# A change to a kernel

A Trainium2 kernel in Tile. Each change is traced through the code before it is run; then its result is given, and at the end why.

## The inputs

From the reference program:

~~~python
D_MODEL = 1024
BATCH = 1
SEQ = 256
DEPTH = 2
HEAD_DIM = 64
A_HEADS = 8
A_KV = 2
B_HEADS = 8
B_KV = 2
C_HEADS = 16
D_FF = 2816
GRID_W = 64
Q_BLOCK = 128
WINDOW = 128
NA_KH = 8
NA_KW = 16
ROPE_THETA = 10000.0
EPS = 1e-6
EVEN_IN = (A_HEADS + 2 * A_KV + B_HEADS + 2 * B_KV) * HEAD_DIM
EVEN_OUT = (A_HEADS + B_HEADS) * HEAD_DIM
ODD_IN = 3 * C_HEADS * HEAD_DIM
ODD_OUT = C_HEADS * HEAD_DIM
NEG_INF = -1e30
DEPTH_2 = 1
N_ATTN_HEADS = 8
ATTN_HEAD_DIM = 64
ATTN_WIDTH = N_ATTN_HEADS * ATTN_HEAD_DIM
N_REC_HEADS = 4
REC_HEAD_DIM = 128
REC_WIDTH = N_REC_HEADS * REC_HEAD_DIM
D_MIX = ATTN_WIDTH + REC_WIDTH
IN_COLS = 3 * ATTN_WIDTH + N_ATTN_HEADS + 4 * REC_WIDTH
CONV_WIDTH = 3
FOX_BLOCK = 128
HGRN_CHUNK = 64
LN_EPS = 1e-5
RMS_EPS = 1e-6
DEEPNORM_ALPHA = (2.0 * DEPTH_2) ** 0.25
DEEPNORM_BETA = (8.0 * DEPTH_2) ** -0.25
_drawn_inputs = setup_inputs
def setup_inputs(seed=0):
    out = dict(first_inputs(seed))
    for name, value in second_inputs(seed + 1).items():
        if name != "x":
            out[name + "_2"] = value
    return out
def setup_inputs(seed=0):
    import zlib
    import numpy as np
    out = dict(_drawn_inputs(seed))
    spreads = {}
    factors = {'a_q_norm': 6.509,
     'a_k_norm': 7.196,
     'b_sink': 8.0,
     'c_rel_bias': 3.087,
     'fox_f_bias_2': 4.666,
     'fox_norm_g_2': 3.433,
     'hgrn_norm_g_2': 6.089,
     'ln_mix_b_2': 2.846,
     'conv_b_2': 8.0,
     'ln_ffn_b_2': 2.737}
    for name, (base, spread) in spreads.items():
        noise = np.random.default_rng([zlib.crc32(name.encode()), seed]).standard_normal(out[name].shape)
        drawn = base * np.exp(spread * noise) if base else spread * noise
        out[name] = __import__('jax').numpy.asarray(drawn.astype(out[name].dtype))
    for name, factor in factors.items():
        out[name] = (out[name] * factor).astype(out[name].dtype)
    return out
~~~

## The kernel

This version passes the check below. Parts that the changes do not touch are left out, as marked.

~~~python
from contextlib import ExitStack
import numpy as np
import concourse.bass as bass
import concourse.tile as tile
from concourse import mybir
from concourse.masks import make_identity
F32 = mybir.dt.float32
F32R = mybir.dt.float32r
AF = mybir.ActivationFunctionType
ALU = mybir.AluOpType
AX = mybir.AxisListType
P = 128
T = 256
D = 1024
DFF = 2816
KD = D // P
KF = DFF // P
BLK = 1024
NSLOT = 22
LOOK = 6
NWB = 5
NRAW = 5
NC1 = 14
NC2 = 7
WARM = 18
NDEF = 6
DEF_STEPS = [0, 0, 0, 1, 1, 1, 0, None, 1] + [i for i in range(2, NDEF) for _ in range(4)]
ORD = ["q0", "va", "q1", "k2", "q2", "k3", "q3", "sg"]
COLS = ["ffn1_norm0", "mix_norm0", "ffn2_norm0", "ffn1_norm1", "mix_norm1", "ffn2_norm1",
        "final_norm", "ln_emb_g", "ln_emb_b", "fox_g", "hgrn_g", "ln_mix_g", "ln_mix_b",
        "conv0", "conv1", "conv2", "convb"]
COLW = [8] * 9 + [4, 4, 8, 8] + [44] * 4
COLO = {n: int(sum(COLW[:i])) for i, n in enumerate(COLS)}
NCOL = int(sum(COLW))
def _wt(w, c0):
    return w[:, c0:c0 + P].reshape(KD, P, P).transpose(1, 0, 2).reshape(1, P, BLK)
def _ws(w):
    n = w.shape[1]
    assert n == 512
    k = w.shape[0] // P
    return w.reshape(k // 2, 2, P, n).transpose(0, 2, 1, 3).reshape(k // 2, P, BLK)
def _wd(w):
    k, m = w.shape[0] // P, w.shape[1] // P
    t = w.reshape(k, P, m, P).transpose(2, 0, 1, 3).reshape(m * k // 8, 8, P, P)
    return t.transpose(0, 2, 1, 3).reshape(m * k // 8, P, BLK)
def _wo(w):
    h = w.shape[0] // 2
    return np.concatenate([_wd(w[:h]), _wd(w[h:])])
def _ffn_blocks(wg, wu, wd):
    out = []
    for i in range(KF):
        out += [_wt(wg, i * P), _wt(wu, i * P)]
    out.append(_wd(wd))
    return np.concatenate(out)
def stage_blocks(stage, a):
# ... lines 56 to 72 left out
    if stage == "mix2":
# ... lines 74 to 79 left out
        for d in ORD:
            if len(d) == 2 and d[1].isdigit():
                out.append(_wt(w, (qa if d[0] == "q" else ka) + int(d[1]) * P))
            else:
                c = {"va": va, "sg": gr}[d]
                out.append(_ws(w[:, c:c + 512]))
        wo = a["w_o_2"][0]
        return np.concatenate(out + [_wd(wo[:512, :768]), _wd(wo[512:, :768]), _wd(wo[:, 768:])])
    if stage == "ffn2":
        w, wd = a["w_up_2"][0], a["w_down_2"][0]
        out = []
        for i in range(KF):
            out += [_wt(w, i * P), _wt(w, DFF + i * P)]
        t = np.concatenate([wd[:, c:c + 256].reshape(KF, P, 256) for c in (512, 768)])
        t = t.reshape(KF // 2, 4, P, 256).transpose(0, 2, 1, 3).reshape(KF // 2, P, BLK)
        return np.concatenate(out + [_ws(wd[:, :512]), t])
    raise KeyError(stage)
HORD = [0, 4, 1, 5, 2, 6, 3, 7]
ON_POOL = {"mix1": (0, 32, 4)}
STAGE_NBLK = {"ffn10": 66, "ffn20": 66, "ffn11": 66, "ffn21": 66, "mix0": 20, "mix1": 32, "mix2": 36, "ffn2": 66}
def _rope_tables():
    f = np.float32
    def cs(pos, dim):
        inv = (f(10000.0) ** (-np.arange(0, dim, 2, dtype=f) / f(dim))).astype(f)
        ang = (pos.astype(f)[:, None] * inv[None, :]).astype(f)
        return np.cos(ang).astype(f), np.sin(ang).astype(f)
# ... lines 106 to 115 left out
def _band_mask():
    q, k = np.arange(T)[:, None], np.arange(T)[None, :]
    m = np.where(np.abs(q - k) <= 128, 0.0, -1e30).astype(np.float32)
    return np.ascontiguousarray(m.reshape(2, P, T).transpose(1, 0, 2)).reshape(P, 512)
def mix0_inputs(a):
    sw = np.concatenate([np.arange(16, 32), np.arange(16), np.arange(48, 64), np.arange(32, 48)])
    g = [a["a_q_norm"][0], a["a_q_norm"][0][sw], a["a_k_norm"][0], a["a_k_norm"][0][sw]]
    g = np.concatenate(g + [a["b_sink"][0][HORD]])
    return {"m0tab": np.concatenate([_rope_tables(), _band_mask()], 1),
            "m0row": np.ascontiguousarray(np.broadcast_to(g, (P, g.size)))}
def col_inputs(a):
    c = lambda v: v.reshape(-1, P).T
    return np.ascontiguousarray(np.concatenate([
        c(a["ffn1_norm"][0]), c(a["mix_norm"][0]), c(a["ffn2_norm"][0]),
        c(a["ffn1_norm"][1]), c(a["mix_norm"][1]), c(a["ffn2_norm"][1]),
        c(a["final_norm"]), c(a["ln_emb_g_2"]), c(a["ln_emb_b_2"]),
        c(a["fox_norm_g_2"][0]), c(a["hgrn_norm_g_2"][0]),
        c(a["ln_mix_g_2"][0]), c(a["ln_mix_b_2"][0]),
        c(a["conv_w_2"][0, 0]), c(a["conv_w_2"][0, 1]), c(a["conv_w_2"][0, 2]),
        c(a["conv_b_2"][0])], axis=1))
def mix1_inputs(a):
    q, k = np.arange(T)[:, None], np.arange(T)[None, :]
    cs = np.clip(q % 64 - 8, 0, 48)
    inside = (k % 64 >= cs) & (k % 64 < cs + 16)
    ri = k // 64 - q // 64 + 7
    ci = np.clip(k % 64 - q % 64 + 15, 0, 30)
    b = np.where(inside, a["c_rel_bias"][0][:, ri, ci], np.float32(-1e30)).reshape(KD, 2, 2, P, T)
    return {"m1bias": np.ascontiguousarray(b.transpose(0, 3, 1, 2, 4)).reshape(KD, P, BLK)}
LEVELS = [64, 32, 16, 8, 4, 2, 1]
# ... lines 145 to 160 left out
def ffn2_inputs(a):
    return {"f2g": np.ascontiguousarray(a["ln_ffn_g_2"].reshape(1, D)),
            "f2b": np.ascontiguousarray(a["ln_ffn_b_2"].reshape(1, D))}
def host_arrays(a, stages):
    w = np.concatenate([stage_blocks(s, a) for s in stages])
    x = a["x"].reshape(T, KD, P).transpose(2, 1, 0)
    return {"wst": w, "xT": np.ascontiguousarray(x), "cols": col_inputs(a), **mix0_inputs(a), **mix1_inputs(a),
            **mix2_inputs(a), **ffn2_inputs(a)}
class K:
    def __init__(self, tc, ctx, aps, stages):
        self.tc, self.nc, self.aps, self.ctx = tc, tc.nc, aps, ctx
        pool = lambda n, b, **k: ctx.enter_context(tc.tile_pool(name=n, bufs=b, **k))
        self.cp = pool("const", 1)
        self.wp = pool("wp", 1)
# ... lines 175 to 180 left out
        self.raw, self.ready = {}, {}
        self.start = {s: sum(STAGE_NBLK[r] for r in stages[:i]) for i, s in enumerate(stages)}
        self.next_unit = self.next_prep = self.cur = 0
        self.n6 = 5
        self.look, self.behind = LOOK, None
    def slot(self, name, dt=F32):
        t = self.sp.tile([P, BLK], dt, tag="slot", name=name, bufs=NSLOT)
        return t
    def tmp(self, tag, n, bufs=2, dt=F32):
        if n == T:
            return self.tp.tile([P, T], dt, tag="c1", name=tag, bufs=NC1)
        if n == 2 * T:
            return self.tp.tile([P, 2 * T], dt, tag="c2", name=tag, bufs=NC2)
        return self.tp.tile([P, n], dt, tag=tag, name=tag, bufs=bufs)
    def mm_ps(self):
        return self.pp.tile([P, 512], F32, tag="mm", name="mm", bufs=4)
    def six_ps(self):
        self.n6 = (self.n6 + 1) % 6
        return self.sc_ps() if self.n6 >= 4 else self.mm_ps()
    def sc_ps(self):
        return self.pp.tile([P, 512], F32, tag="sc", name="sc", bufs=2)
    def aux_ps(self):
        return self.pp.tile([P, 512], F32, tag="tr", name="aux", bufs=2)
    def load_unit(self, parts=1):
        if self.next_unit >= self.nblk:
            return
        u = self.next_unit
        self.next_unit += 1
        r = self.wp.tile([P, BLK], F32, tag="raw", name="raw", bufs=NRAW)
        n = BLK // parts
        for c in range(0, BLK, n):
            self.nc.sync.dma_start(out=r[:, c:c + n], in_=self.aps["wst"][u][:, c:c + n])
        self.raw[u] = r
    def load_part(self, i):
        if i == 0:
            self.raw[0] = self.wp.tile([P, BLK], F32, tag="raw", name="raw", bufs=NRAW)
            self.next_unit += 1
        c = slice(i * BLK // 2, (i + 1) * BLK // 2)
        self.nc.sync.dma_start(out=self.raw[0][:, c], in_=self.aps["wst"][0][:, c])
    def load_late(self, out, src):
        with self.tc.issue_after(self.first_norm.ins):
            self.nc.gpsimd.dma_start(out=out, in_=src)
    def on_pool(self, b):
        for s, (p0, p1, m) in ON_POOL.items():
            n = b - self.start[s]
            if p0 <= n < p1 and n % m == 0:
                return True
        return False
    def prep_parts(self, parts):
# ... lines 230 to 232 left out
        wh = self.wp.tile([P, BLK], F32R, tag="wh", name="wh", bufs=NWB)
        wl = self.wp.tile([P, BLK], F32R, tag="wl", name="wl", bufs=NWB)
# ... lines 235 to 242 left out
    def prep(self, parts=1):
# ... lines 244 to 248 left out
        wh = self.wp.tile([P, BLK], F32R, tag="wh", name="wh", bufs=NWB)
        wl = self.wp.tile([P, BLK], F32R, tag="wl", name="wl", bufs=NWB)
# ... lines 251 to 258 left out
    def block(self):
        b = self.cur
        self.cur += 1
        with ExitStack() as st:
            for i in self.behind or ():
                st.enter_context(self.tc.issue_after(i.ins))
            while self.next_prep < min(self.nblk, b + self.look):
                self.prep()
        return self.ready.pop(b)
    def mm2(self, ps, wh, wl, x2, first, last):
        mm = self.nc.tensor.matmul
        if first:
            mm(ps, wh, x2, start=True, stop=False)
        mm(ps[:, :T], wl, x2[:, :T], start=False, stop=False, skip_group_check=True)
        if not first:
            mm(ps, wh, x2, start=False, stop=last)
    def mm3(self, ps, wh, wl, xh, xl, first, last):
        mm = self.nc.tensor.matmul
        mm(ps, wh, xh, start=first, stop=False)
        mm(ps, wh, xl, start=False, stop=False)
        mm(ps, wl, xh, start=False, stop=last)
    def proj_t(self, ps):
        wh, wl = self.block()
        for k in range(KD):
            s = slice(k * P, (k + 1) * P)
            if ps.shape[1] == 2 * T:
                self.mm2(ps, wh[:, s], wl[:, s], self.x2(k), k == 0, k == KD - 1)
            else:
                self.mm3(ps, wh[:, s], wl[:, s], self.xh(k), self.xl(k), k == 0, k == KD - 1)
    def proj_n(self, ps, after=None):
        for kb in range(KD // 2):
            wh, wl = self.block()
            for kk in range(2):
                k = 2 * kb + kk
                c = slice(kk * 512, (kk + 1) * 512)
                for tt in range(2):
                    s = slice(tt * P, (tt + 1) * P)
                    xh, xl = self.xh(k)[:, s], self.xl(k)[:, s]
                    self.mm3n(ps[tt], xh, xl, wh[:, c], wl[:, c], k == 0, k == KD - 1)
            if kb == 0 and after is not None:
                after()
            yield
    def mm3n(self, ps, xh, xl, wh, wl, first, last):
        mm = self.nc.tensor.matmul
        mm(ps, xh, wh, start=first, stop=False)
        mm(ps, xh, wl, start=False, stop=False)
        mm(ps, xl, wh, start=False, stop=last)
    @staticmethod
    def hi(t, k):
        return t[k // 2][:, (k % 2) * 2 * T:(k % 2) * 2 * T + T]
    @staticmethod
    def lo(t, k):
        return t[k // 2][:, (k % 2) * 2 * T + T:(k % 2 + 1) * 2 * T]
    @staticmethod
    def both(t, k):
        return t[k // 2][:, (k % 2) * 2 * T:(k % 2 + 1) * 2 * T]
    def xh(self, k):
        return self.hi(self.xs, k)
    def xl(self, k):
        return self.lo(self.xs, k)
    def x2(self, k):
        return self.both(self.xs, k)
    def x(self, k):
        return self.xt[:, k * T:(k + 1) * T]
    def col(self, n, j):
        o = COLO[n] + j
        return self.cols[:, o:o + 1]
    def setup(self):
        nc = self.nc
        self.xt = self.cp.tile([P, KD * T], F32, name="xt")
        self.cols = self.cp.tile([P, NCOL], F32, name="cols")
        nc.scalar.dma_start(out=self.cols[:, :COLW[0]], in_=self.aps["cols"][:, :COLW[0]])
        nc.scalar.preload_act_table_set("natural_log_exp_and_others")
        self.ones = self.cp.tile([P, P], F32, name="ones")
# ... lines 333 to 346 left out
        self.ident = self.cp.tile([P, P], F32, name="ident")
        make_identity(nc, self.ident)
        self.eye = {1.0: self.ident}
        self.eps = self.cp.tile([P, 3], F32, name="eps")
# ... lines 351 to 353 left out
    def norm_begin(self):
        self.xs = [self.slot(f"xs{i}", F32R) for i in range(KD // 2)]
    def norm_tile(self, j, gain):
        self.norm_split(j, gain)
        self.norm_sum(j)
    def norm_split(self, j, gain):
        nc = self.nc
        g = self.col(gain, j)
        a = nc.scalar.activation(self.xh(j), self.x(j), AF.Copy, scale=g)
        v = nc.vector.scalar_tensor_tensor(out=self.xl(j), in0=self.x(j), scalar=g,
                                           in1=self.xh(j).bitcast(F32), op0=ALU.mult, op1=ALU.subtract)
        self.last_split = a, v
    def norm_sum_first(self):
        nc = self.nc
        for j in range(KD):
            sq = self.tmp("sq", T)
            with self.tc.issue_after(self.last_split[0].ins):
                nc.scalar.activation(sq, self.x(j), AF.Square)
            if j:
                acc = self.tmp("acc", T)
                with self.tc.issue_after(self.last_split[1].ins):
                    e = nc.gpsimd if j == KD - 1 else nc.vector
                    self.last_acc = e.tensor_tensor(out=acc, in0=sq, in1=self.acc, op=ALU.add)
                if j < KD - 1:
                    self.early = self.last_acc
                self.acc = acc
            else:
                self.acc = sq
        self.first_norm = self.last_acc
    def norm_sum(self, j):
        nc = self.nc
        sq = self.tmp("sq", T)
        nc.gpsimd.tensor_tensor(out=sq, in0=self.x(j), in1=self.x(j), op=ALU.mult)
        if j:
            acc = self.tmp("acc", T)
            self.last_acc = nc.gpsimd.tensor_tensor(out=acc, in0=sq, in1=self.acc, op=ALU.add)
            self.acc = acc
        else:
            self.acc = sq
    def stat_cols(self, maps):
        ps = self.aux_ps()
        n = len(maps)
        for tt in range(2):
            for i, a in enumerate(maps):
                self.nc.tensor.matmul(ps[:, tt * n + i:tt * n + i + 1], a[:, tt * P:(tt + 1) * P],
                                      self.ones[:, 0:1], start=True, stop=True)
        return ps[:, :2 * n]
    def rsqrt(self, ss, scale, out, eps=0):
        nc = self.nc
        n = out.shape[1]
        y, u, t = [self.tmp(f"nw{i}", 16, 3)[:, :n] for i in range(3)]
        nc.scalar.activation(u, ss, AF.Identity, scale=scale, bias=self.eps[:, eps:eps + 1])
        nc.scalar.activation(y, u, AF.Ln)
        nc.scalar.activation(y, y, AF.Exp, scale=-0.5)
        nc.gpsimd.tensor_tensor(out=t, in0=y, in1=y, op=ALU.mult)
        nc.gpsimd.tensor_tensor(out=t, in0=t, in1=u, op=ALU.mult)
        nc.gpsimd.tensor_scalar(out=t, in0=t, scalar1=-0.5, scalar2=1.5, op0=ALU.mult, op1=ALU.add)
        nc.gpsimd.tensor_tensor(out=out, in0=t, in1=y, op=ALU.mult)
        return out
    def bcast_in(self, cols, sign=(1.0,)):
        dg = self.tmp("dg", len(cols) * T)
        for i, c in enumerate(cols):
            for tt in range(2):
                o = i * T + tt * P
                self.nc.scalar.activation(dg[:, o:o + P], self.eye[sign[i]], AF.Copy, scale=c[:, tt:tt + 1])
        return dg
    def bcast_out(self, dg, name):
        n = dg.shape[1]
        ps = self.aux_ps()
        self.nc.tensor.matmul(ps[:, :n], self.ones, dg, start=True, stop=True)
        out = self.tmp(name, n)
        self.nc.scalar.activation(out, ps[:, :n], AF.Copy)
        return out
    def bcast(self, cols, name):
        return self.bcast_out(self.bcast_in(cols), name)
    def norm_end(self, bcast=True):
        ss = self.stat_cols([self.acc])
        self.rcol = self.rsqrt(ss, 1.0 / D, self.tmp("rc", 2, 2))
        if bcast:
            self.rb = self.bcast([self.rcol], "rb")
    def norm_bcast(self):
        nc = self.nc
        ps = self.aux_ps()[:, :T]
        nc.tensor.matmul(ps, self.ones, self.acc, start=True, stop=True)
        u, y, t = [self.tmp(f"nb{i}", T) for i in range(3)]
        nc.scalar.activation(u, ps, AF.Identity, scale=1.0 / D, bias=self.eps[:, 0:1])
        nc.scalar.activation(y, u, AF.Ln)
        nc.scalar.activation(y, y, AF.Exp, scale=-0.5)
        nc.vector.scalar_tensor_tensor(out=t, in0=y, scalar=-0.5, in1=y, op0=ALU.mult, op1=ALU.mult)
        nc.vector.tensor_tensor(out=t, in0=t, in1=u, op=ALU.mult)
        self.rb = self.tmp("rb", T)
        nc.vector.scalar_tensor_tensor(out=self.rb, in0=t, scalar=1.5, in1=y, op0=ALU.add, op1=ALU.mult)
    def ln_exp_tables(self):
        with self.tc.issue_after(self.last_act.ins):
            self.nc.scalar.preload_act_table_set("natural_log_exp_and_others")
    def ffn(self, next_gain, first=False):
        nc = self.nc
        h2 = [self.slot(f"h{i}", F32R) for i in range(KF // 2)]
        if not first:
            self.norm_bcast()
        for i in range(KF):
            pg = self.six_ps()
            if i == 0 and first:
                self.look = 2
                self.proj_t(pg)
                self.norm_sum_first()
                self.norm_bcast()
                self.look = LOOK
            else:
                self.proj_t(pg)
            pu = self.six_ps()
            self.proj_t(pu)
            s = self.tmp("s", T)
            self.fold(s, pg)
            nc.vector.tensor_tensor(out=s, in0=s, in1=self.rb, op=ALU.mult)
            sg = self.tmp("sg", T)
            self.last_act = nc.scalar.activation(sg, s, AF.Silu)
            hp = self.tmp("hp", T)
            self.fold(hp, pu)
            nc.vector.tensor_tensor(out=hp, in0=hp, in1=sg, op=ALU.mult)
            nc.scalar.activation(self.hi(h2, i), hp, AF.Copy)
            nc.vector.tensor_tensor(out=self.lo(h2, i), in0=hp, in1=self.hi(h2, i).bitcast(F32), op=ALU.subtract)
        self.ln_exp_tables()
        if next_gain is not None:
            self.norm_begin()
        n = 0
        for j in range(KD):
            ps = self.mm_ps()
            for k in range(KF):
                if n % 8 == 0:
                    wh, wl = self.block()
                s = slice((n % 8) * P, (n % 8 + 1) * P)
                n += 1
                self.mm2(ps, wh[:, s], wl[:, s], self.both(h2, k), k == 0, k == KF - 1)
            t = self.tmp("t", T)
            self.fold(t, ps)
            nc.vector.scalar_tensor_tensor(out=t, in0=t, scalar=0.5, in1=self.rb,
                                           op0=ALU.mult, op1=ALU.mult)
            nc.vector.tensor_tensor(out=self.x(j), in0=self.x(j), in1=t, op=ALU.add)
            if next_gain is not None:
                self.norm_tile(j, next_gain)
            else:
                self.trans_tile(j)
    def fold(self, out, ps):
        self.nc.scalar.activation(out, ps[:, T:], AF.Copy)
        self.nc.vector.tensor_tensor(out=out, in0=ps[:, :T], in1=out, op=ALU.add)
    def split_q(self, dst, src, scale):
        for h in range(2):
            own, other = slice(64 * h, 64 * h + 64), slice(64 - 64 * h, 128 - 64 * h)
            self.nc.scalar.activation(dst[own, h], src[own], AF.Copy, scale=scale)
            self.nc.vector.scalar_tensor_tensor(out=dst[other, h], in0=src[own], scalar=scale,
                                                in1=dst[own, h].bitcast(F32), op0=ALU.mult, op1=ALU.subtract)
    def split_k(self, dst, low, src):
        for h in range(2):
            own = slice(64 * h, 64 * h + 64)
            for i in range(2):
                self.nc.scalar.activation(dst[64 * i:64 * i + 64, h], src[own], AF.Copy)
            self.nc.vector.tensor_tensor(out=low[own, h], in0=src[own], in1=dst[own, h].bitcast(F32),
                                         op=ALU.subtract)
    def zero_others(self, t):
        for h in range(2):
            self.nc.gpsimd.memset(t[64 - 64 * h:128 - 64 * h, h].bitcast(F32), 0.0)
    def head_scores(self, q, k, low, h):
        ps = self.sc_ps().rearrange("p (a b) -> p a b", a=2)
        for qt in range(2):
            c = slice(qt * P, (qt + 1) * P)
            if low is None:
                self.nc.tensor.matmul(ps[:, qt], q[:, c], k[:, h], start=True, stop=True)
                continue
            self.nc.tensor.matmul(ps[:, qt], q[:, h, c], k[:, h], start=True, stop=False)
            self.nc.tensor.matmul(ps[:, qt], q[:, h, c], low[:, h], start=False, stop=True)
        return ps
    def head_exp(self, p, nm, den):
        for qt in range(2):
            self.nc.scalar.activation(p[:, qt], p[:, qt], AF.Exp, bias=nm[:, qt:qt + 1],
                                      accum_out=den[:, qt:qt + 1])
    def head_norm(self, p, den):
        nc = self.nc
        rd = self.tmp("rd", 2, 3)
        nc.vector.reciprocal(rd, den)
        for qt in range(2):
            e = nc.gpsimd if qt == 0 else nc.vector
            e.tensor_scalar(out=p[:, qt], in0=p[:, qt], scalar1=rd[:, qt:qt + 1], scalar2=None, op0=ALU.mult)
    def head_T(self, p):
        nc = self.nc
        ps = self.aux_ps().rearrange("p (a b) -> p a b", a=2)
        for qt in range(2):
            for kt in range(2):
                nc.tensor.transpose(ps[:, kt, qt * P:(qt + 1) * P], p[:, qt, kt * P:(kt + 1) * P], self.ident)
        pT = self.tmp("pT", 2 * T).rearrange("p (a b) -> p a b", a=2)
        nc.scalar.activation(pT, ps, AF.Copy)
        return pT
    def pair_pv(self, po, heads):
        for kt in range(2):
            for half, (v, pT) in enumerate(heads):
                self.nc.tensor.matmul(po[half * 64:half * 64 + 64, :T], v[kt], pT[:, kt],
                                      start=kt == 0, stop=kt == 1)
    def split_tile(self, dh, dl, src):
        self.nc.scalar.activation(dh, src, AF.Copy)
        self.nc.vector.tensor_tensor(out=dl, in0=src, in1=dh.bitcast(F32), op=ALU.subtract)
    def attention(self, heads, soft, oh, ol, done):
        n = len(heads)
        st = {}
        for i in range(n + 3):
# ... lines 558 to 567 left out
            j = i - 3
            if 0 <= j < n and st[j][3] == 1:
                po = self.mm_ps()
                t = st[j][2]
                self.pair_pv(po, [(st[o][1], st[o][4]) for o in (j - 1, j)])
                del st[j - 1], st[j]
                self.split_tile(oh(t), ol(t), po[:, :T])
                done.append(t)
            yield
    def mix0(self, next_gain):
# ... lines 578 to 580 left out
        row = self.ap_.tile([P, 264], F32, tag="m0row", name="m0row", bufs=1)
# ... lines 582 to 595 left out
        def proj(dst, after=None):
            ps = [self.mm_ps() for _ in range(2)]
            yield from self.proj_n(ps, after)
            for tt in range(2):
                nc.scalar.activation(dst[:, tt], ps[tt], AF.Copy, scale=self.rcol[:, tt:tt + 1])
# ... lines 601 to 614 left out
        def rot(src, dst, h, n, sub):
            for tt in range(2):
                C, S = gq[:, n, tt, 0], gq[:, n, tt, 1]
# ... lines 618 to 625 left out
                SS = S.rearrange("p (g s d) -> p g s d", g=g, s=2).unsqueeze(1).to_broadcast([P, h, g, 2, sub // 2])
# ... lines 627 to 630 left out
        def tr(src, c0):
            ps = self.aux_ps()[:, :T]
            for tt in range(2):
                nc.tensor.transpose(ps[:, tt * P:(tt + 1) * P], src[:, tt, c0:c0 + P], self.ident)
            return ps
# ... lines 636 to 643 left out
        kp = self.ap_.tile([P, 2, T], F32, tag="kp", name="kp", bufs=1)
        self.zero_others(kp)
        kl = self.ap_.tile([P, 2, T], F32R, tag="klo", name="kl", bufs=1)
# ... lines 647 to 649 left out
        def q_in(b):
            if b == 0:
                rq.append(rms(q[0], 8, "q", False))
                rot(q[0], qr[0], 8, 0, 32)
            else:
                rot(q[1], qr[1], 8, 2, 64)
        def k_in(b):
            if b == 0:
                rms(ka, 2, "k", True)
                rot(ka, kr[:, 0], 2, 1, 32)
            else:
                rot(kb, kr[:, 1], 2, 2, 64)
        def k_T(b):
            if b == FIRST:
                ps = tr(kr[:, b], 0)
                for h in range(2):
                    own = slice(64 * h, 64 * h + 64)
                    nc.scalar.activation(kp[own, h], ps[own], AF.Copy)
            else:
                self.split_k(kT, kl, tr(kr[:, b], 0))
        def q_T(b, t):
            if b == FIRST:
                nc.scalar.activation(qp[:, t], tr(qr[b], t * P), AF.Copy, scale=0.125)
            else:
                self.split_q(qT(b, t), tr(qr[b], t * P), 0.125)
        FIRST, SECOND = 1, 0
# ... lines 676 to 688 left out
        OH = lambda t: oh[t // 4][:, (t % 4) * T:(t % 4 + 1) * T]
        OL = lambda t: ol[t // 4][:, (t % 4) * T:(t % 4 + 1) * T]
        den, nm = [self.tmp(n, 32, 1).rearrange("p (g t h) -> p g t h", g=2, t=2) for n in ("gden", "gnm")]
        def soft_a(i, ps, p):
            mx = self.tmp("mx", 2, 3)
            r = rq[0][:, i:16:8]
            nc.vector.tensor_reduce(out=mx, in_=ps, axis=AX.X, op=ALU.max)
            nc.vector.scalar_tensor_tensor(out=nm[:, 0, :, i], in0=mx, scalar=-1.0, in1=r,
                                           op0=ALU.mult, op1=ALU.mult)
            return [r[:, 0:1], r[:, 1:2]]
        def soft_b(i, ps, p):
            mx = self.tmp("mx", 2, 3)
            for qt in range(2):
                nc.vector.tensor_tensor_reduce(out=p[:, qt], in0=ps[:, qt], in1=band[:, qt], scale=1.0,
                                               scalar=-3e38, op0=ALU.add, op1=ALU.max,
                                               accum_out=mx[:, qt:qt + 1])
            nc.vector.tensor_scalar(out=nm[:, 1, :, i], in0=mx, scalar1=-1.0, scalar2=nsink[:, i:i + 1],
                                    op0=ALU.mult, op1=ALU.min)
            return None
# ... lines 708 to 754 left out
        att = group(FIRST)
        self.look = 1
        for _ in proj(q[SECOND]):
            pass
        self.look = LOOK
        for _ in range(6):
            next(att)
        q_in(SECOND)
        for n, _ in enumerate(att):
            if n % 2 == 0 and n < 8:
                q_T(SECOND, n // 2)
        self.interleave(self.out_half(OH, OL, 0, None), group(SECOND))
# ... lines 767 to 769 left out
    def mix1(self, next_gain):
        nc = self.nc
        bias = {}
        def load_bias(t):
            b = self.slot("m1b")
            nc.gpsimd.dma_start(out=b, in_=self.aps["m1bias"][t])
            bias[t] = b.rearrange("p (n k) -> p n k", n=4)
        v = []
        for g in range(2):
# ... lines 779 to 782 left out
            for tt in range(2):
                nc.scalar.activation(vt[:, tt], ps[tt], AF.Copy, scale=self.rcol[:, tt:tt + 1])
            v.append(vt)
            load_bias(g)
        oh = [self.slot(f"oh{i}", F32R) for i in range(2)]
        ol = [self.slot(f"ol{i}", F32R) for i in range(2)]
        OH = lambda t: oh[t // 4][:, (t % 4) * T:(t % 4 + 1) * T]
        OL = lambda t: ol[t // 4][:, (t % 4) * T:(t % 4 + 1) * T]
        qk = {}
        lows = [self.ap_.tile([P, 2, T], F32R, tag=f"kl{i}", name="kl", bufs=1) for i in range(2)]
# ... lines 793 to 823 left out
                if t + 2 < KD:
                    load_bias(t + 2)
            return p
        def head(t, half):
            c = (2 * t + half) % 8 * 64
            return lambda: (*qk[t], [v[t // 4][:, kt, c:c + 64] for kt in range(2)], t, half) if t in qk else None
        main = qkproj()
        for _ in range(8):
            next(main)
        done = []
        att = self.attention([head(t, half) for t in range(KD) for half in range(2)], soft, OH, OL, done)
        self.interleave(main, att, stop_main=True)
        while len(done) < 4:
            next(att)
        self.interleave(self.out_half(OH, OL, 0, None), att)
        self.norm_begin()
        for _ in self.out_half(OH, OL, 1, next_gain):
            pass
    def ln_begin(self):
        self.lacc, self.ln_n = None, 0
    def ln_tile(self, z, w):
        nc = self.nc
        if self.lacc is None:
            self.lacc = z, w
            return
        acc = self.tmp("lacc", 2 * T, 2)
        self.ln_n += 1
        for i, v in enumerate((z, w)):
            e = nc.vector if i == 0 or self.ln_n == KD - 1 else nc.gpsimd
            e.tensor_tensor(out=acc[:, i * T:i * T + T], in0=v, in1=self.lacc[i], op=ALU.add)
        self.lacc = acc[:, :T], acc[:, T:]
        self.sums = acc
    def ln_end(self, eps, g, b):
        blocks = [self.def_proj(i) for i in range(NDEF)]
        with self.tc.manual_schedule(engines={mybir.EngineType.PE}):
            self.norm_begin()
            out, ready, known = [], [], False
            self.look = 1
            for i in DEF_STEPS:
                if i is None:
                    self.behind = self.ln_stats(eps)
                    known, self.look = True, LOOK
                elif next(blocks[i]) is not None:
                    ready.append(i)
                while known and ready:
                    i = ready.pop(0)
                    out.append(self.def_out(i))
                    if i in (1, 3):
                        self.ln_apply(g, b, range(4) if i == 1 else range(4, 8))
        self.behind = None
        return out
    def ln_stats(self, eps):
        nc = self.nc
        ps = self.aux_ps()
        nc.tensor.matmul(ps, self.ones, self.sums, start=True, stop=True)
        r = self.aux_ps()
        m2, u, y, t = [self.tmp(f"ls{i}", T) for i in range(4)]
        nc.scalar.activation(m2, ps[:, :T], AF.Square, scale=1.0 / D)
        nc.vector.scalar_tensor_tensor(out=u, in0=ps[:, T:], scalar=1.0 / D, in1=m2, op0=ALU.mult, op1=ALU.subtract)
        nc.scalar.activation(r[:, :T], ps[:, :T], AF.Copy, scale=1.0 / D)
        nc.vector.tensor_scalar(out=u, in0=u, scalar1=0.0, scalar2=eps, op0=ALU.max, op1=ALU.add)
        nc.scalar.activation(y, u, AF.Ln)
        nc.scalar.activation(y, y, AF.Exp, scale=-0.5)
        nc.vector.scalar_tensor_tensor(out=t, in0=y, scalar=0.5, in1=y, op0=ALU.mult, op1=ALU.mult)
        nc.vector.tensor_tensor(out=t, in0=t, in1=u, op=ALU.mult)
        v = nc.vector.scalar_tensor_tensor(out=r[:, T:], in0=t, scalar=1.5, in1=y, op0=ALU.subtract, op1=ALU.mult)
        mA = self.tmp("mA", 2 * T)
        nc.scalar.activation(mA[:, :T], ps[:, :T], AF.Copy, scale=1.0 / D)
        a = nc.scalar.activation(mA[:, T:], r[:, T:], AF.Copy)
        self.mA = {nc.vector: r, nc.gpsimd: mA}
        return a, v
    def ln_apply(self, g, b, tiles):
        nc = self.nc
        for j in tiles:
            x = self.x(j)
            e = nc.gpsimd if j % 2 else nc.vector
            r = self.mA[e]
            y = self.tmp("ly", T)
            e.tensor_tensor(out=y, in0=r[:, :T], in1=x, op=ALU.subtract)
            e.tensor_tensor(out=y, in0=y, in1=r[:, T:], op=ALU.mult)
            nc.scalar.activation(self.xh(j), y, AF.Identity, scale=self.col(g, j), bias=self.col(b, j))
            nc.scalar.activation(x, y, AF.Identity, scale=self.col(g, j), bias=self.col(b, j))
            nc.vector.tensor_tensor(out=self.xl(j), in0=x, in1=self.xh(j).bitcast(F32), op=ALU.subtract)
    def def_begin(self, g, b):
        nc = self.nc
        self.dps = {}
        self.dh = [self.slot(f"dh{i}", F32R) for i in range(3)]
        self.dl = [self.slot(f"dl{i}", F32R) for i in range(3)]
        for i in range(3):
            n = min(3, KD - 3 * i)
            for o, c in ((256, g), (257, b)):
                src = self.cols[:, COLO[c] + 3 * i:COLO[c] + 3 * i + n].unsqueeze(2)
                dh = self.dh[i][:, :774].rearrange("p (k c) -> p k c", k=3)[:, :n, o:o + 1]
                dl = self.dl[i][:, :774].rearrange("p (k c) -> p k c", k=3)[:, :n, o:o + 1]
                nc.vector.tensor_copy(dh, src)
                nc.vector.tensor_tensor(out=dl, in0=src, in1=dh.bitcast(F32), op=ALU.subtract)
    def def_tile(self, j, gain):
        nc = self.nc
        o = (j % 3) * 258
        h, l = self.dh[j // 3][:, o:o + T], self.dl[j // 3][:, o:o + T]
        nc.scalar.activation(h, self.x(j), AF.Copy, scale=gain)
        nc.vector.scalar_tensor_tensor(out=l, in0=self.x(j), scalar=gain, in1=h.bitcast(F32),
                                       op0=ALU.mult, op1=ALU.subtract)
    def def_proj(self, i):
        ps = self.six_ps()
        self.dps[i] = ps
        wh, wl = self.block()
        for k in range(KD):
            s = slice(k * P, (k + 1) * P)
            o = (k % 3) * 258
            self.mm3(ps[:, :258], wh[:, s], wl[:, s], self.dh[k // 3][:, o:o + 258],
                     self.dl[k // 3][:, o:o + 258], k == 0, k == KD - 1)
            if k % 2 == 1:
                yield i if k == KD - 1 else None
    def def_out(self, i):
        nc = self.nc
        ps = self.dps.pop(i)
        wb = self.tmp("wgb", 2, 4)
        nc.vector.tensor_copy(wb, ps[:, 256:258])
        v = self.tmp("dv", T)
        r = self.mA[nc.vector]
        nc.vector.scalar_tensor_tensor(out=v, in0=self.mA[nc.gpsimd][:, :T], scalar=wb[:, 0:1], in1=ps[:, :T],
                                       op0=ALU.mult, op1=ALU.subtract)
        nc.vector.tensor_tensor(out=v, in0=v, in1=r[:, T:], op=ALU.mult)
        return v, wb[:, 1:2]
    def trans_tile(self, j):
        nc = self.nc
        if j == 0:
            self.ln_begin()
            self.def_begin("ln_emb_g", "ln_emb_b")
            self.g2, self.gg = self.tmp("g2", KD, 1), self.tmp("gg", KD, 1)
            g = self.cols[:, COLO["final_norm"]:COLO["final_norm"] + KD]
            with self.tc.issue_after(self.early.ins):
                nc.vector.tensor_tensor(out=self.g2, in0=g, in1=g, op=ALU.mult)
                nc.vector.tensor_scalar(out=self.g2, in0=self.g2, scalar1=1e-5, scalar2=None, op0=ALU.add)
                nc.vector.tensor_tensor(out=self.gg, in0=g, op=ALU.mult,
                                        in1=self.cols[:, COLO["ln_emb_g"]:COLO["ln_emb_g"] + KD])
        x, g = self.x(j), self.col("final_norm", j)
        z, w = self.tmp("lz", T, 2), self.tmp("lw", T, 2)
        nc.vector.scalar_tensor_tensor(out=w, in0=x, scalar=self.g2[:, j:j + 1], in1=x, op0=ALU.mult, op1=ALU.mult)
        self.def_tile(j, self.gg[:, j:j + 1])
        nc.scalar.activation(z, x, AF.Copy, scale=g)
        self.ln_tile(z, w)
        nc.scalar.activation(x, x, AF.Copy, scale=g)
    def trans(self):
        return self.ln_end(1e-11, "ln_emb_g", "ln_emb_b")
    def mix2(self, first):
        nc = self.nc
        ALPHA = 2.0 ** 0.25
        fa = self.ap_.tile([P, 64], F32, tag="m2fa", name="m2fa", bufs=1)
        self.load_late(fa, self.aps["m2fa"])
        fb = self.ap_.tile([P, 1], F32, tag="m2fb", name="m2fb", bufs=1)
        self.load_late(fb[:8], self.aps["m2fb"])
        tri = self.ap_.tile([P, P], F32, tag="m2tri", name="m2tri", bufs=1)
        self.load_late(tri, self.aps["m2tri"])
        msk = self.ap_.tile([P, BLK], mybir.dt.uint8, tag="m2msk", name="m2msk", bufs=1)
# ... lines 980 to 984 left out
        for tt in range(2):
            pf = self.slot("patf")
            nc.gpsimd.dma_start(out=pf, in_=self.aps["m2pat"][tt])
            pat.append((pf, self.slot("patr", F32R)))
        qrT = self.slot("qrT").rearrange("p (h t) -> p h t", h=4)
        for t in range(4):
            v, b = first[t]
            self.last_act = nc.scalar.activation(qrT[:, t], v, AF.Silu, bias=b)
        fq, fk = [self.slot(n).rearrange("p (h t) -> p h t", h=4) for n in ("fq", "fk")]
        for t in range(2):
            v, b = first[4 + t]
            nc.scalar.activation(fk[:, t], v, AF.Identity, bias=b)
        self.ln_exp_tables()
        with self.tc.issue_after(self.last_act.ins):
            for pf, pr in pat:
                nc.scalar.activation(pr, pf, AF.Copy)
        pat = [pr for _, pr in pat]
        ps = self.aux_ps()
        for k in range(KD):
            nc.tensor.matmul(ps[:8, :T], fa[:, k * 8:(k + 1) * 8], self.x(k), start=k == 0, stop=k == KD - 1)
        nf, na, ng = [self.tmp(n, T, 1)[:8] for n in ("s", "sg", "hp")]
        nc.vector.tensor_scalar(out=nf, in0=ps[:8, :T], scalar1=fb[:8], scalar2=-1.0, op0=ALU.add, op1=ALU.mult)
        nc.vector.scalar_tensor_tensor(out=na, in0=nf, scalar=-1.0, in1=nf, op0=ALU.mult, op1=ALU.min)
# ... lines 1008 to 1014 left out
        scr = self.dp.tile([8, T], F32, name="scr")
# ... lines 1016 to 1035 left out
        def projn(dst, fn=AF.Copy):
            ps = [self.mm_ps() for _ in range(2)]
            yield from self.proj_n(ps)
            for tt in range(2):
                nc.scalar.activation(dst[:, tt], ps[tt], fn)
# ... lines 1041 to 1051 left out
        va = nat("va")
        sg = nat("sgr")
        made = {"k0", "k1"}
        def main():
            for d in ORD:
                if d == "va":
                    yield from projn(va)
                    made.add(d)
                    continue
                if d == "sg":
                    g = projn(sg)
                    while fox in live:
                        yield
# ... lines 1065 to 1074 left out
        def hgrn_a():
            for h in range(4):
                while h > len(done) + 1:
                    yield
                E = [self.slot(f"E{tt}").rearrange("p (l t) -> p l t", l=8) for tt in range(2)]
# ... lines 1080 to 1101 left out
        def hgrn_b():
            for h in range(4):
                while h not in hE:
                    yield
                E = hE.pop(h)
                k3 = kT[:, h].rearrange("p (t c) -> p t c", t=2)
                q3 = qrT[:, h].rearrange("p (t c) -> p t c", t=2)
                A = self.ap_.tile([P, 3, P], F32, tag="A", name="A", bufs=2)
                nc.gpsimd.memset(A, 0.0)
                for l2 in range(4):
                    ps = self.six_ps().rearrange("p (a b) -> p a b", a=2)
                    for li in range(2):
                        l = 2 * l2 + li
# ... lines 1115 to 1129 left out
                for tt in range(2):
# ... lines 1131 to 1133 left out
                    nc.scalar.activation(jk, ps[:, tt * P:(tt + 1) * P], AF.Square,
                                         accum_out=ssr[:, tt * 4 + h:tt * 4 + h + 1])
                done.append(h)
                yield
        def mixT(dst, src, gain):
            ps = self.aux_ps()
            for tt in range(2):
                nc.tensor.transpose(ps[:, tt * P:(tt + 1) * P], mixn[tt][:, src * P:(src + 1) * P], self.ident)
            self.last_mix = nc.scalar.activation(OH(dst), ps[:, :T], AF.Copy, scale=gain)
            nc.vector.scalar_tensor_tensor(out=OL(dst), in0=ps[:, :T], scalar=gain, in1=OH(dst).bitcast(F32),
                                           op0=ALU.mult, op1=ALU.subtract)
        def hgrn_end(rr):
            for h in range(4):
                for tt in range(2):
                    o = mixn[tt][:, 512 + h * P:512 + (h + 1) * P]
                    nc.vector.scalar_tensor_tensor(out=o, in0=o, scalar=rr[:, tt * 4 + h:tt * 4 + h + 1],
                                                   in1=sg[:, tt, h * P:(h + 1) * P], op0=ALU.mult, op1=ALU.mult)
            for t in range(4):
                mixT(4 + t, 4 + t, self.col("hgrn_g", t))
        kd = self.slot("kd").rearrange("p (h k) -> p h k", h=8)
        kb = [self.slot(f"kb{g}").rearrange("p (h k) -> p h k", h=4) for g in range(2)]
        def fox_bias():
            for g in range(2):
                h = slice(4 * g, 4 * g + 4)
                nc.gpsimd.dma_start(out=kb[g], in_=scr[h, :].partition_broadcast(P))
                t = tri.unsqueeze(1).to_broadcast([P, 4, P])
                nc.gpsimd.tensor_tensor(out=kd[:, h], in0=kb[g][:, :, :P], in1=t, op=ALU.add)
                nc.gpsimd.tensor_tensor(out=kb[g][:, :, P:], in0=kb[g][:, :, P:], in1=t, op=ALU.add)
        den = self.tmp("fden", 16, 1)
        def fox():
            n = 8
            st = {}
            for i in range(n + 3):
                while i < n and not {f"q{i // 2}", f"k{i // 2}"} <= made or i == 3 and "va" not in made:
                    yield
                if i < n:
# ... lines 1170 to 1199 left out
                if 0 <= j < n:
# ... lines 1201 to 1208 left out
                    if j % 4 == 3:
                        g = j // 4
                        rd = self.tmp("frd", 8, 2).rearrange("p (t h) -> p t h", t=2)
                        dv = den.rearrange("p (t h) -> p t h", t=2)[:, :, g * 4:g * 4 + 4]
                        nc.vector.reciprocal(rd, dv)
                        ss = self.tmp("fss", 8, 2)
                        for tt in range(2):
# ... lines 1216 to 1233 left out
        OH = lambda t: oh[t // 4][:, (t % 4) * T:(t % 4 + 1) * T]
        OL = lambda t: ol[t // 4][:, (t % 4) * T:(t % 4 + 1) * T]
# ... lines 1236 to 1238 left out
        live = [fox]
        tick = 0
        while gens:
            for g in list(gens):
                if tick < g[2]:
                    continue
                g[3] += g[1]
                while g[3] >= 10:
                    g[3] -= 10
                    try:
                        next(g[0])
                    except StopIteration:
                        gens.remove(g)
                        if g is fox_run:
                            live.clear()
                        break
            tick += 1
        rr = self.rsqrt(ssr, 1.0 / P, self.tmp("rrr", 8, 1))
        with self.tc.issue_after(self.last_mix.ins):
            for tt in range(2):
                self.last_act = nc.scalar.activation(sg[:, tt], sg[:, tt], AF.Silu)
        self.ln_exp_tables()
        hgrn_end(rr)
        for _ in self.out_half(OH, OL, 0, None, ALPHA, six=True, tiles=range(6)):
            pass
        self.ln_begin()
        self.def_begin("ln_mix_g", "ln_mix_b")
        for _ in self.out_half(OH, OL, 1, None, None, True, tiles=range(6)):
            pass
        for _ in self.out_half(OH, OL, 0, None, ALPHA, True, tiles=range(6, 8), kn=8):
            pass
        return self.ln_end(1e-5, "ln_mix_g", "ln_mix_b")
    def ffn2(self, first):
        nc = self.nc
        h2 = [self.slot(f"h{i}", F32R) for i in range(KF // 2)]
        x2 = [self.slot(f"x2n{i}") for i in range(2)]
        for i in range(KF):
            y = []
            for u in range(2):
                c = u * KF + i
                t = self.tmp("s" if u == 0 else "sg", T)
                if 2 * i + u < len(first):
                    ps, b = first[2 * i + u]
                    nc.scalar.activation(ps, ps, AF.Identity, bias=b)
                else:
                    ps = self.six_ps()[:, :T]
                    self.proj_t(ps)
                nc.scalar.activation(t, ps, AF.Identity, scale=self.col("conv2", c), bias=self.col("convb", c))
                nc.vector.scalar_tensor_tensor(out=t[:, 1:], in0=ps[:, :T - 1], scalar=self.col("conv1", c),
                                               in1=t[:, 1:], op0=ALU.mult, op1=ALU.add)
                nc.vector.scalar_tensor_tensor(out=t[:, 2:], in0=ps[:, :T - 2], scalar=self.col("conv0", c),
                                               in1=t[:, 2:], op0=ALU.mult, op1=ALU.add)
                y.append(t)
            self.last_act = nc.scalar.activation(y[0], y[0], AF.Gelu)
            hp = self.tmp("hp", T)
            nc.gpsimd.tensor_tensor(out=hp, in0=y[0], in1=y[1], op=ALU.mult)
            nc.scalar.activation(self.hi(h2, i), hp, AF.Copy)
            nc.vector.tensor_tensor(out=self.lo(h2, i), in0=hp, in1=self.hi(h2, i).bitcast(F32), op=ALU.subtract)
            if 8 <= i < 16:
                j = i - 8
                ps = self.aux_ps()
                for tt in range(2):
                    nc.tensor.transpose(ps[:, tt * P:(tt + 1) * P], self.x(j)[:, tt * P:(tt + 1) * P], self.ident)
                    nc.scalar.activation(x2[tt][:, j * P:(j + 1) * P], ps[:, tt * P:(tt + 1) * P], AF.Copy,
                                         scale=2.0 ** 0.25)
        self.ln_exp_tables()
        gb = [self.slot(n) for n in ("lng", "lnb")]
        for t, n in zip(gb, ("f2g", "f2b")):
            nc.gpsimd.dma_start(out=t, in_=self.aps[n].to_broadcast([P, D]))
        st = self.tmp("bst", 36, 1).rearrange("p (t h s) -> p t h s", t=2, h=3)
        n = 0
        for gi, (c0, cw) in enumerate(((0, 512), (512, 256), (768, 256))):
            ps = [self.mm_ps()[:, :cw] for _ in range(2)]
            held = []
            for k in range(KF):
                o = n % BLK
                if o == 0:
                    wh, wl = self.block()
                n += cw
                w = wh[:, o:o + cw], wl[:, o:o + cw]
                late = gi == 2 and k >= KF - 16
                if late:
                    held.append((k, w))
                for tt in range(1 if late else 2):
                    self.down(ps[tt], h2, k, tt, w)
# ... lines 1324 to 1353 left out
    def down(self, ps, h2, k, tt, w):
        s = slice(tt * P, (tt + 1) * P)
        self.mm3n(ps, self.hi(h2, k)[:, s], self.lo(h2, k)[:, s], *w, k == 0, k == KF - 1)
    def proj_t_steps(self, ps):
        wh, wl = self.block()
        for k in range(KD):
            s = slice(k * P, (k + 1) * P)
            self.mm3(ps, wh[:, s], wl[:, s], self.xh(k), self.xl(k), k == 0, k == KD - 1)
            if k % 4 == 3:
                yield
    def out_half(self, oh, ol, half, gain, alpha=None, ln=False, six=False, tiles=range(KD), kn=4):
        nc = self.nc
        n = 0
        for j in tiles:
            ps = (self.six_ps() if six else self.mm_ps())[:, :T]
            for k in range(kn):
                if n % 8 == 0:
# ... lines 1371 to 1388 left out
    def interleave(self, main, side, stop_main=False, ratio=1):
        live = [main] + [side] * ratio
        while live:
            for g in list(live):
                if g not in live:
                    continue
                try:
                    next(g)
                except StopIteration:
                    live = [o for o in live if o is not g]
                    if g is main and stop_main:
                        return
    def run(self):
        self.setup()
        self.norm_begin()
        first = self.prep_parts(2)
        for j in range(KD):
            self.norm_split(j, "ffn1_norm0")
            if j % 4 == 1:
                next(first)
        for _ in first:
            pass
        self.ffn("mix_norm0", True)
# ... lines 1412 to 1417 left out
STAGES = ["ffn10", "mix0", "ffn20", "ffn11", "mix1", "ffn21", "mix2", "ffn2"]
def kernel(**inputs):
# ... lines 1420 to 1425 left out
    for n, v in arrays.items():
        aps[n] = nc.dram_tensor(n, v.shape, mybir.dt.from_np(v.dtype), kind="ExternalInput").ap()
    aps["out"] = nc.dram_tensor("out", (1, T, D), F32, kind="ExternalOutput").ap()
# ... lines 1429 to 1434 left out
~~~

## The check

Each version is built for the chip and then run in the instruction-level simulator with its race detector on. The run must end, and the outputs must be finite and agree with the reference within bounds. A version can fail by a data race, a semaphore race, a deadlock, NaN or inf, wrong values, a read of memory that it has not written, or a refusal by the build. The simulator fills memory that was never written with NaN and refuses most reads of bytes that still belong to an earlier tile. Tile gives a tile its slot at its first write; tiles of one tag take their slots in the order in which the code first writes them, while other ready work may be reordered; a deadlock over slots is found when the kernel is built.

## Change 1, to the kernel above

~~~diff
--- before.py
+++ after.py
@@ -452,25 +452,23 @@
         if not first:
             self.norm_bcast()
         for i in range(KF):
-            pg = self.six_ps()
-            if i == 0 and first:
-                self.look = 2
-                self.proj_t(pg)
-                self.norm_sum_first()
-                self.norm_bcast()
-                self.look = LOOK
-            else:
-                self.proj_t(pg)
-            pu = self.six_ps()
-            self.proj_t(pu)
-            s = self.tmp("s", T)
-            self.fold(s, pg)
+            y = []
+            for u in range(2):
+                ps = self.six_ps()
+                if i + u == 0 and first:
+                    self.look = 2
+                self.proj_t(ps)
+                t = self.tmp("s" if u == 0 else "hp", T)
+                self.fold(t, ps)
+                if i + u == 0 and first:
+                    self.norm_sum_first()
+                    self.norm_bcast()
+                    self.look = LOOK
+                y.append(t)
+            s, hp = y
             nc.vector.tensor_tensor(out=s, in0=s, in1=self.rb, op=ALU.mult)
-            sg = self.tmp("sg", T)
-            self.last_act = nc.scalar.activation(sg, s, AF.Silu)
-            hp = self.tmp("hp", T)
-            self.fold(hp, pu)
-            nc.vector.tensor_tensor(out=hp, in0=hp, in1=sg, op=ALU.mult)
+            self.last_act = nc.scalar.activation(s, s, AF.Silu)
+            nc.vector.tensor_tensor(out=hp, in0=hp, in1=s, op=ALU.mult)
             nc.scalar.activation(self.hi(h2, i), hp, AF.Copy)
             nc.vector.tensor_tensor(out=self.lo(h2, i), in0=hp, in1=self.hi(h2, i).bitcast(F32), op=ALU.subtract)
         self.ln_exp_tables()
@@ -855,6 +853,8 @@
         self.sums = acc
     def ln_end(self, eps, g, b):
         blocks = [self.def_proj(i) for i in range(NDEF)]
+        dv = [self.slot(f"dv{i}") for i in range(2)]
+        self.dv = [dv[i // 4][:, i % 4 * T:(i % 4 + 1) * T] for i in range(NDEF)]
         with self.tc.manual_schedule(engines={mybir.EngineType.PE}):
             self.norm_begin()
             out, ready, known = [], [], False
@@ -940,7 +940,7 @@
         ps = self.dps.pop(i)
         wb = self.tmp("wgb", 2, 4)
         nc.vector.tensor_copy(wb, ps[:, 256:258])
-        v = self.tmp("dv", T)
+        v = self.dv[i]
         r = self.mA[nc.vector]
         nc.vector.scalar_tensor_tensor(out=v, in0=self.mA[nc.gpsimd][:, :T], scalar=wb[:, 0:1], in1=ps[:, :T],
                                        op0=ALU.mult, op1=ALU.subtract)
@@ -1272,7 +1272,7 @@
         nc = self.nc
         h2 = [self.slot(f"h{i}", F32R) for i in range(KF // 2)]
         x2 = [self.slot(f"x2n{i}") for i in range(2)]
-        for i in range(KF):
+        for i in (3, 4, 0, 5, 6, 1, 7, 8, 2, *range(9, KF)):
             y = []
             for u in range(2):
                 c = u * KF + i
~~~

### Trace

1. The diff by hunk.
 - `ffn`: the pair of projections becomes a loop over `u`. The fold of the gate tile moves ahead of `norm_sum_first`/`norm_bcast`, and the fold of the up tile moves ahead of the Silu. Silu runs in place on `s`, and tag-`c1` tile `sg` is gone.
 - `ln_end`: two tiles `dv0`, `dv1` of tag `slot` (NSLOT 22, [128,1024] F32) hold the six deferred outputs, four in the first and two in the second.
 - `def_out`: `v` is a view of those tiles, where it was a `c1` tile (NC1 14).
 - `ffn2`: the order of `i` becomes 3, 4, 0, 5, 6, 1, 7, 8, 2, 9..21. It touches `first`, the weight stream and the first-write order of `h0..h10`.

2. `ffn`, first trip with `first=True`. For i=0, u=0, `ps` is one of the six banks. `self.look = 2` precedes `proj_t` as before. `fold(t, ps)` writes `t` by ScalarE, then VectorE adds `ps[:, :T]`. Next come eight `sq` and seven `acc` tiles of `c1`, then `nb0..nb2` and `rb`. Could `s`, held until `rb` exists, exhaust 14 `c1` slots? Each `sq` and each old `acc` is released by the next add, and nothing in that chain reads `s`. With `s` held, 13 slots still serve a chain that needs about three at a time, then four for the broadcast. The chain has no link back to `s`, so this closes.

3. `ffn`, later trips. For i=10, `s` and `hp` are folded, `s` is multiplied by `rb`, Silu writes `s` over itself at equal addresses, and `hp` is multiplied by `s`. Each value is written before its read under the same name: `s, hp = y`. `last_act` is still the Silu of i=21 when `ln_exp_tables` runs. The values are unchanged. The last trip is the same. PSUM demand falls, since each bank is freed by its own fold.

4. `ffn2` weight stream. Are blocks still matched to their projection? `stage_blocks("ffn2")` emits gate and up for i = 0, 1, 2, ..., so blocks 0..5 belong to i=0..2 and were consumed by `def_proj(0..5)`. In the loop, `2 * i + u < len(first)` with six entries is true only for i<3. The remaining i occur as 3, 4, 5, 6, 7, 8, 9..21, ascending, so blocks 6, 7, 8, ... go to their owners. Values hold.

5. `ffn2` buffers. `h2[i // 2]` is first written in the order h1, h2, h0, h3, h4, ... Both halves of h0 are filled at i=0 and i=1, and h1 is filled by i=3 and i=2. All are written before the down projection reads them. The transposes for 8 <= i < 16 still meet all j = 0..7. `dv0`, `dv1` stay live until i=2, in position nine. Together with 11 h, 2 x2n and 4 xs that is 19 of 22; `dh`/`dl` (6) are released by the deferred projections. No shortage is visible there.

6. `dv` indexing. `dv[i // 4][:, i % 4 * T:(i % 4 + 1) * T]`: i=0..3 take columns 0..1023 of `dv0`, and i=4, 5 take columns 0..511 of `dv1`. No overlap, and every shape is [128,256]. VectorE may write an SBUF F32 view. So `dv0` is first written by `def_out(0)` and `dv1` by `def_out(4)`.

7. What gates `def_out(4)`? Its first instruction is `nc.vector.tensor_copy(wb, ps[:, 256:258])` with `wb = self.tmp("wgb", 2, 4)`. n is 2, so neither the `c1` nor the `c2` branch applies, and the tag `wgb` has 4 slots. Six are taken, by i=0..5. `wb` 0..3 fill the four slots. `wb` 4 needs one of the first four to be released.

8. When is `wb` 0 released? `def_out` returns `v, wb[:, 1:2]`, so its last reader is the consumer of `first`. After `trans`, that is `mix2`: `nc.scalar.activation(qrT[:, t], v, AF.Silu, bias=b)` with `v, b = first[t]`. `wb` 0..3 are read by the trips t=0..3 of exactly this line. No other line reads `b` of those entries earlier. So `wb` 4 waits on a Silu that writes `qrT`.

9. What does that Silu need? `qrT = self.slot("qrT")...`, tag `slot`, and trip t=0 is its first write. The first writes of tag `slot` in the printed lines from `ln_end` on are, in code order: `dv0` (`def_out(0)`), xs tiles (`ln_apply`), `dv1` (`def_out(4)`), then in `mix2` the `patf` loads, then `qrT`. Tiles of one tag are first written in code order, so `qrT` cannot take its slot before `dv1` has taken its own, even with slots free. Some lines of `mix2` before it are left out, but they sit after `trans` and cannot move `dv1` behind `qrT`.

10. The chain closes:
 - the first write of `dv1` is `scalar_tensor_tensor(out=v, ..., scalar=wb[:, 0:1], ...)` in `def_out(4)`, which reads `wb` 4;
 - `wb` 4 needs the release of a `wgb` slot, so at least one Silu of t=0..3;
 - every one of these Silus writes `qrT`, whose first write is placed after `dv1`'s.
 Could another of `wb` 1..3 be released earlier? Their Silus write the same `qrT` tile, so no.

11. Does the version before escape this? There `v` was a `c1` tile. `def_out(4)` could wait for `wgb` while the Silu of `first[0]` took `qrT` in tag `slot`, with no `slot` tile of the deferred path first written from `ln_end` on ahead of it except xs, which `ln_apply` writes after `def_out(1)` and `def_out(3)`. Both need only `wb` 0..3. So the wait was met by reordered ready work, and moving `dv` into tag `slot` adds the closing edge.

12. The `mix2` to `ffn2` boundary. There the reader of `b` is `nc.scalar.activation(ps, ps, AF.Identity, bias=b)`, in place on `dv0` or `dv1`, with no new slot. `wb` 4 and `wb` 5 are released for by i=0 (`b` 0 and 1), whose inputs come from `def_out(0)` and `def_out(1)`. Moving i=0 behind 3 and 4 adds no data edge to it. This site shows no cycle of its own.

13. Weighing. Arithmetic, weight order, view bounds and slot totals hold. The circular wait between tag `wgb` (4 slots for 6 tiles) and the order of tag `slot` does not depend on timing, and it arises at the `trans`/`mix2` boundary while the kernel is being scheduled. The forecast is a deadlock over slots, found when the kernel is built, before any value is computed.

Verdict before the run: it deadlocks (chance of passing: 6 in 100).

### Result

The version deadlocked.

~~~text
DeadlockException: Deadlock detected!
Tile A_11568 (needed by I-11569, InstMemset from kernel.py::1110) is waiting for a slot of tag 'A' (without tag= or offset=, a tile's tag is its name) of pool 'att' (bufs=2); all of that tag's slots are held by A_11098, A_11354.
Tile wgb_10677 (needed by I-10678, InstTensorCopy from kernel.py::942) is waiting for a slot of tag 'wgb' (without tag= or offset=, a tile's tag is its name) of pool 'tmp' (bufs=4); all of that tag's slots are held by wgb_10502, wgb_10512, wgb_10583, wgb_10618.
Tile mm_10868 (needed by I-10876, InstMatmult from kernel.py::303) is waiting for a slot of tag 'mm' (without tag= or offset=, a tile's tag is its name) of pool 'ps' (bufs=4); all of that tag's slots are held by mm_10646, mm_10681, mm_10768, mm_10769.
Tile wh_10870 (needed by I-10872, InstActivation from kernel.py::254) is waiting for a slot of tag 'wh' (without tag= or offset=, a tile's tag is its name) of pool 'wp' (bufs=5); all of that tag's slots are held by wh_10682, wh_10770, wh_10788, wh_10806, wh_10824.
Tile raw_10874 (needed by I-10875, InstDMACopy from kernel.py::212) is waiting for a slot of tag 'raw' (without tag= or offset=, a tile's tag is its name) of pool 'wp' (bufs=5); all of that tag's slots are held by raw_10686, raw_10774, raw_10792, raw_10810, raw_10828.
If the tiles on a line above must be live at the same time, raise bufs= for their tag or give some of them another tag.
  line 1429, in kernel: with tile.TileContext(nc, schedule_with_timeline_sim=True) as tc, ExitStack() as ctx:
~~~

## Trying a fix

Steps 7 to 10 found this fault. The waiting `wgb_10677` is `wb` 4 at line 942; the four held `wgb` tiles are `wb` 0 to 3. Their Silu readers need `qrT`, ordered behind `dv1`. All six deferred tiles therefore need slots before `mix2`.

~~~diff
--- before.py
+++ after.py
@@ -939,5 +939,5 @@
         nc = self.nc
         ps = self.dps.pop(i)
-        wb = self.tmp("wgb", 2, 4)
+        wb = self.tmp("wgb", 2, NDEF)
         nc.vector.tensor_copy(wb, ps[:, 256:258])
         v = self.dv[i]
~~~

With six `wgb` slots, `def_out(4)` and `def_out(5)` wait for no Silu, so `dv1` is written and `qrT` can follow. At the next `ln_end`, the old six tiles have readers early in `mix2`. Two more tiles of eight data bytes per partition, with padding, add little space. A full SBUF, or a second slot cycle in left-out parts of `mix2`, is the remaining risk; the printed slot counts make both unlikely. Chance of passing: 85 in 100.

The patched version passed the check.

The run confirms that `bufs=NDEF` cures the build deadlock with every hunk of change 1 kept; the patched version was not run on a chip. It gives up some SBUF space. "All six deferred tiles therefore need slots before `mix2`" is too strong: by the printed lines a fifth would let `def_out(4)` write `dv1`, though no run tried five. The printed counts give no SBUF total. Another place to mend is the tag of `v`, which would take back that hunk.

## Why change 1 failed

The deciding rule is the stated Tile rule: tiles of one tag are first written in the order in which the code writes them, even with slots free. A first write that waits for a second tag therefore holds back every later tile of its own tag. Before the change `v` was a `c1` tile, so the fifth deferred output could wait while `qrT` took its slot.

On a chip. The build stops while the instructions are being ordered, so no program exists and nothing reaches a chip.

The trace in hindsight. Steps 7 to 10 decided it, and they hold. The passing run with only the `wgb` count raised bears out that wait.

Step 5 is inexact on one point: `dv0` holds `first[0]` to `first[3]`, so its last readers are at i=1, in position six, and only `dv1` lives until i=2. Its total of 19 is an upper bound also because i=2 stands ninth, when only h0 to h4 have been written. The forecast does not rest on it.

The patched version keeps the merged `ffn` loop, the new `ffn2` order and the `dv` tiles of tag `slot`, which supports steps 2 to 6 together, though no run tested a hunk alone. It also passes the `mix2`/`ffn2` boundary of step 12, but with six `wgb` slots, so that step's reading with four is not tested.

To carry over. When a tile is moved to another pool tag, list which tiles of that tag are first written after it, and check whether its first write needs anything, such as a slot of a second tag, that can come only after the first write of one of those later tiles.
